# A change to a kernel

A Trainium2 kernel in Tile. Each change is traced through the code before it is run; then its result is given, and at the end why.

## The reference

~~~python
import numpy as np
def setup_inputs():
    N, E, D = 512, 65536, 1024
    return {
        "features": np.random.randn(N, D).astype(np.float32),
        "src": np.random.randint(0, N, size=(E,)).astype(np.int64),
        "dst": np.random.randint(0, N, size=(E,)).astype(np.int64),
        "w": np.random.randn(D, D).astype(np.float32),
    }
def reference(features, src, dst, w):
    N, D = features.shape
    src_feat = features[src]
    msg = src_feat @ w
    out = np.zeros((N, D), dtype=np.float32)
    np.add.at(out, dst, msg)
    return out.astype(np.float32)
import numpy as _np_drawn
_drawn = setup_inputs
def setup_inputs():
    _np_drawn.random.seed(125018694)
    return _drawn()
~~~

## The kernel

This version passes the check below.

~~~python
from contextlib import ExitStack
import concourse.bass as bass
import concourse.tile as tile
from concourse import bass_utils, mybir
from concourse._compat import with_exitstack
from concourse.masks import make_identity
F32 = mybir.dt.float32
F16 = mybir.dt.float16
BF16 = mybir.dt.bfloat16
F8 = mybir.dt.float8e5
F8E4 = mybir.dt.float8e4
I32 = mybir.dt.int32
I16 = mybir.dt.int16
U8 = mybir.dt.uint8
Alu = mybir.AluOpType
Act = mybir.ActivationFunctionType
DR = mybir.MatmulPerfMode.DoubleRow
P = 128
N = 512
D = 1024
E = 65536
NT = E // P
NS = N // P
ND = D // P
LANES = 4
KR = 32
KU = 25
HALVES = 2
HR = P // HALVES
BK = 4
BT = HALVES * BK
NB = NT // BT
WD, WS = 64, 32
NW = WS + WD
FAR = -(2.0 ** 39)
BITS = (2, 3, 4, 7, 8, 0)
CHUNKS = (32, 64, 96, 160, 160)
def count_in_full(ctx, tc, sb, ring, psum, raw, f_sb, w_sb, out):
    nc = tc.nc
    ident = sb.tile([P, P], F16, name="ident")
    make_identity(nc, ident[:])
    ft_sb = sb.tile([P, ND, NS, P], F16, name="ft_sb")
    h_sb = sb.tile([P, NS, D], F16, name="h_sb")
    for i in range(NS):
        ps = psum.tile([P, ND, P], F16, name="ft_ps", tag="bank")
        for m in range(ND):
            nc.tensor.transpose(ps[:, m, :], f_sb[:, i, m * P : (m + 1) * P], ident[:])
        nc.vector.tensor_copy(ft_sb[:, :, i, :], ps[:])
        for h in range(2):
            ps = psum.tile([P, 512], F32, name="h_ps", tag="bank")
            for m in range(ND):
                nc.tensor.matmul(
                    ps[:], ft_sb[:, m, i, :], w_sb[:, m, h * 512 : (h + 1) * 512], start=(m == 0), stop=(m == ND - 1)
                )
            nc.vector.tensor_copy(h_sb[:, i, h * 512 : (h + 1) * 512], ps[:])
    keys = sb.tile([P, 2, NT], I16, name="keys")
    low = sb.tile([P, NT], I16, name="low")
    bits = sb.tile([P, NT], I16, name="bits")
    nc.vector.tensor_copy(keys[:, 1, :], raw[:, 0, :, 0])
    nc.vector.tensor_copy(low[:], raw[:, 1, :, 0])
    nc.vector.tensor_scalar(keys[:, 0, :], low[:], 3, 7, op0=Alu.bitwise_and, op1=Alu.logical_shift_left)
    for m, right in ((384, 2), (28, 0), (96, 5)):
        nc.vector.tensor_scalar(bits[:], low[:], m, right, op0=Alu.bitwise_and, op1=Alu.logical_shift_right)
        nc.vector.tensor_tensor(keys[:, 0, :], keys[:, 0, :], bits[:], op=Alu.add)
    W = 4
    wide = sb.tile([P, N], I16, name="wide")
    nc.gpsimd.iota(wide[:], pattern=[[1, N]], base=0, channel_multiplier=0)
    zero = sb.tile([P, N], BF16, name="zero")
    nc.vector.memset(zero[:], 0.0)
    full = [psum.tile([P, N], F32, name=f"full{i}", tag="bank") for i in range(NS)]
    for i in range(NS):
        nc.tensor.matmul(full[i][:], zero[:, 0:P], zero[:], start=True, stop=False, skip_group_check=True)
    key = sb.tile([P, 2, W], I16, name="key")
    hot = sb.tile([P, 2, W, N], BF16, name="hot")
    with tc.For_i(0, NT, W) as t:
        nc.vector.tensor_copy(key[:, 0, :], keys[:, 0, bass.ds(t, W)])
        nc.vector.tensor_copy(key[:, 1, :], keys[:, 1, bass.ds(t, W)])
        for a in range(2):
            nc.vector.tensor_tensor(
                hot[:, a],
                wide[:].unsqueeze(1).broadcast_to([P, W, N]),
                key[:, a].unsqueeze(2).broadcast_to([P, W, N]),
                op=Alu.is_equal,
            )
        for u in range(W):
            for i in range(NS):
                nc.tensor.matmul(
                    full[i][:], hot[:, 0, u, i * P : (i + 1) * P], hot[:, 1, u, :],
                    start=False, stop=False, skip_group_check=True,
                )
    whole = sb.tile([P, N], I32, name="whole")
    part = sb.tile([P, N], I32, name="part")
    c16 = sb.tile([P, 2, NS, N], F16, name="c16")
    for i in range(NS):
        nc.tensor.matmul(full[i][:], zero[:, 0:P], zero[:], start=False, stop=True, skip_group_check=True)
        nc.vector.tensor_copy(whole[:], full[i][:])
        nc.vector.tensor_scalar(part[:], whole[:], 255, None, op0=Alu.bitwise_and)
        nc.vector.tensor_copy(c16[:, 0, i, :], part[:])
        nc.vector.tensor_scalar(part[:], whole[:], 8, None, op0=Alu.logical_shift_right)
        nc.vector.tensor_copy(c16[:, 1, i, :], part[:])
    for b in range(NS):
        o_sb = ring.tile([P, D], F32, name="o_full", tag="o_full", bufs=1)
        for h in range(2):
            ps = [psum.tile([P, 512], F32, name=f"part_ps{a}", tag="bank") for a in range(2)]
            for a in range(2):
                for i in range(NS):
                    nc.tensor.matmul(
                        ps[a][:], c16[:, a, i, b * P : (b + 1) * P], h_sb[:, i, h * 512 : (h + 1) * 512],
                        start=(i == 0), stop=(i == NS - 1),
                    )
            o = o_sb[:, h * 512 : (h + 1) * 512]
            nc.vector.tensor_copy(o, ps[0][:])
            nc.vector.scalar_tensor_tensor(o, ps[1][:], 256.0, o, op0=Alu.mult, op1=Alu.add)
        nc.sync.dma_start(out[b * P : (b + 1) * P, :], o_sb[:])
@with_exitstack
def kernel_body(
    ctx: ExitStack,
    tc: tile.TileContext,
    features: bass.AP,
    src: bass.AP,
    dst: bass.AP,
    w: bass.AP,
    out: bass.AP,
):
    nc = tc.nc
    sb = ctx.enter_context(tc.tile_pool(name="sb", bufs=1))
    ring = ctx.enter_context(tc.tile_pool(name="ring", bufs=4))
    acc = ctx.enter_context(tc.tile_pool(name="acc", bufs=1, space=bass.MemoryType.PSUM))
    psum = ctx.enter_context(tc.tile_pool(name="psum", bufs=6, space=bass.MemoryType.PSUM))
    order = ExitStack()
    order.enter_context(tc.manual_schedule())
    v = nc.vector
    raw = sb.tile([P, 2, NT, 4], I16, name="raw")
    src_v = src.rearrange("(p j) -> p j", p=P)
    dst_v = dst.rearrange("(p j) -> p j", p=P)
    for lo, hi in ((0, 32), (32, 128), (128, NT)):
        nc.sync.dma_start(raw[:, 0, lo:hi], dst_v[:, lo:hi].bitcast(I16))
        (nc.scalar if lo == 0 else nc.sync).dma_start(raw[:, 1, lo:hi], src_v[:, lo:hi].bitcast(I16))
    f_sb = sb.tile([P, NS, D], F16, name="f_sb")
    w_sb = sb.tile([P, ND, D], F16, name="w_sb")
    def load_f():
        for u in range(4):
            nc.gpsimd.dma_start(
                f_sb[32 * u : 32 * u + 32],
                features[128 * u : 128 * u + 128].rearrange("(k y i) d -> y k i d", k=4, i=NS),
            )
    def load_w(h):
        nc.gpsimd.dma_start(
            w_sb[:, 4 * h : 4 * h + 4, :],
            w[512 * h : 512 * h + 512, :].rearrange("(m p) d -> p m d", p=P),
        )
    row = sb.tile([P, 1], I16, name="row")
    nc.gpsimd.iota(row[:], pattern=[[0, 1]], base=0, channel_multiplier=1)
    shift = sb.tile([P, 5], I16, name="shift")
    nc.gpsimd.iota(shift[:], pattern=[[1, 5]], base=0, channel_multiplier=0)
    codes = sb.tile([P, 3, KR], BF16, name="codes")
    nc.gpsimd.memset(codes[:], 0.0)
    nc.gpsimd.memset(codes[:, 0, 10:11], FAR)
    nc.gpsimd.memset(codes[:, 1, 11:12], FAR)
    nc.gpsimd.memset(codes[:, 0:2, 22:23], 27.0 * 2.0**14)
    nc.gpsimd.memset(codes[:, 2, 23:24], -12.0 * 2.0**14)
    nc.gpsimd.memset(codes[:, 2, 24:25], 24.0 * 2.0**14)
    even = sb.tile([P, 2], F32, name="even")
    nc.gpsimd.memset(even[:], 0.0)
    for l in range(LANES):
        nc.gpsimd.memset(even[KR * l : KR * l + KR, l % 2 : l % 2 + 1], 1.0)
    ones = sb.tile([P, 1], F32, name="ones")
    nc.gpsimd.memset(ones[:], 1.0)
    feats = [sb.tile([P, max(CHUNKS) // BK, KR], I32, name=f"feat{a}") for a in range(2)]
    blank = sb.tile([P, P], BF16, name="blank")
    v.memset(blank[:], 0.0)
    for a in range(2):
        nc.scalar.copy(
            feats[a][:, :, KU:KR], blank[:].bitcast(I32)[:, 0:1].unsqueeze(2).broadcast_to([P, max(CHUNKS) // BK, KR - KU])
        )
    junk = psum.tile([P, 512], F32, name="junk", tag="bank")
    def warm(n):
        for _ in range(n):
            nc.tensor.matmul(
                junk[:], blank[0:HR, :], blank[0:HR, :].unsqueeze(1).broadcast_to([HR, 4, P]), start=True, stop=True
            )
    wbit = sb.tile([P, 5], I16, name="wbit")
    code_t = sb.tile([P, NW], BF16, name="code_t")
    code_2 = sb.tile([P, 2, NW], BF16, name="code_2")
    v.tensor_tensor(wbit[:], row[:].broadcast_to([P, 5]), shift[:], op=Alu.logical_shift_right)
    v.tensor_scalar(wbit[:], wbit[:], 1, None, op0=Alu.bitwise_and)
    for c in range(2):
        for o, x in (
            (codes[:, 0:2, c : c + 9 : 2], wbit[:].unsqueeze(1).broadcast_to([P, 2, 5])),
            (codes[:, 2, 12 + c : 12 + c + 9 : 2], wbit[:]),
        ):
            v.tensor_scalar(o, x, float(c), FAR, op0=Alu.is_equal, op1=Alu.mult)
    v.transpose(code_t[:], codes[:].rearrange("p g r -> p (g r)"))
    for a in range(2):
        v.tensor_scalar(code_2[:, a, :], code_t[:], even[:, a : a + 1], None, op0=Alu.mult)
    warm(8)
    todo = []
    ready = [0]
    credit = [0.0]
    def do():
        op, ns, z = todo.pop(0)
        op()
        credit[0] -= ns
        ready[0] = z or ready[0]
    def spend(ns):
        credit[0] += ns
        while todo and credit[0] >= todo[0][1]:
            do()
    def need(z):
        while ready[0] < z:
            do()
            credit[0] = max(credit[0], 0.0)
    def then(op, n, rate, z=None):
        todo.append((op, 70 + n * rate, z))
    raw8 = raw[:].rearrange("p a t x -> p a (t x)").bitcast(U8).rearrange("p a (t x) -> p a t x", x=8)
    pack = [sb.tile([P, 2, 2, max(CHUNKS) // BK, 2], I32, name=f"pack{a}") for a in range(2)]
    side = [sb.tile([P, max(CHUNKS) // BK, 2], I16, name=f"side{a}") for a in range(2)]
    rows = sb.tile([P, NT // BK, KR], I32, name="rows")
    rows8 = rows[:].rearrange("p g e -> p (g e)").bitcast(F8).rearrange("p (g e) -> p g e", e=P)
    def prep(a, lo, n):
        G = n // BK
        g0 = lo // BK
        feat = feats[a % 2][:, 0:G]
        f16 = feats[a % 2][:].rearrange("p g r -> p (g r)").bitcast(I16).rearrange("p (g r) -> p g r", r=2 * KR)[:, 0:G]
        x = pack[a % 2]
        x16 = x[:].rearrange("p h a g c -> p (h a g c)").bitcast(I16).rearrange(
            "p (h a g c) -> p h a g c", h=2, a=2, c=4)[:, :, :, 0:G]
        x8 = x[:].rearrange("p h a g c -> p (h a g c)").bitcast(U8).rearrange(
            "p (h a g c) -> p h a g c", h=2, a=2, c=8)[:, :, :, 0:G]
        w16 = side[a % 2][:, 0:G]
        def narrow(h):
            then(lambda: v.tensor_copy(
                x8[:, h, :, :, 0:4], raw8[:, :, lo : lo + n, h].rearrange("p a (g t) -> p a g t", t=BK)
            ), 2 * n, 0.52)
        def bit(q):
            left = 5 - BITS[q] % 8
            op = Alu.logical_shift_left if left >= 0 else Alu.logical_shift_right
            i = x16[:, BITS[q] // 8, 0:2 if q < 5 else 1]
            o = f16[:, :, 4 * q : 4 * q + 48].rearrange("p g (a z) -> p a g z", a=2)[:, :, :, 0:4] if q < 5 else f16[:, :, 20:24].unsqueeze(1)
            then(lambda: v.tensor_scalar(o, i, abs(left), 0x2020, op0=op, op1=Alu.bitwise_and), 2 * n if q < 5 else n, 0.26)
        def value(o, i, m, k):
            then(lambda: v.tensor_scalar(o, i, m, k, op0=Alu.bitwise_and, op1=Alu.bitwise_xor), n // 2, 0.26)
        dst, sr = x16[:, 0, 0, :, 0:2], x16[:, 0, 1, :, 0:2]
        narrow(0)
        narrow(1)
        value(f16[:, :, 44:46], dst, 0x6060, 0x0C0C)
        value(w16, dst, 0x0202, 0x0C0C)
        for h in range(2):
            then(lambda h=h: v.tensor_scalar(x16[:, h, :, :, 2:4], x16[:, h, :, :, 0:2], -1, None, op0=Alu.bitwise_xor), n, 0.26)
        value(f16[:, :, 46:48], sr, 0x6363, 0x0F0F)
        bit(0)
        bit(1)
        then(lambda: v.scalar_tensor_tensor(f16[:, :, 48:50], sr, 0x6060, w16, op0=Alu.bitwise_and, op1=Alu.bitwise_or), n // 2, 1.04)
        for q in range(2, 6):
            bit(q)
        step = 4 if a == 0 else 8
        for h in range(0, G, step):
            e = min(h + step, G)
            then(lambda h=h, e=e: v.transpose(
                rows[:, g0 + h : g0 + e].rearrange("p g r -> p (g r)"), feat[:, h:e].rearrange("p g r -> p (g r)")
            ), 32 * (e - h), 1.04, g0 + e)
    hot = [None] * NB
    def score(b):
        ps = [psum.tile([P, BK, NW], F32, name="score", tag="bank", padded_shape=[P, BK, 128]) for _ in range(HALVES)]
        for k in range(0, BK, 2):
            for a in range(HALVES):
                r = slice(HR * a, HR * a + HR)
                nc.tensor.matmul(
                    ps[a][:, k : k + 2, :], rows8[r, (b * BK + k) // 2, :], code_2[r], start=True, stop=True
                )
        return ps
    def clip(b, ps):
        hot[b] = []
        for a in range(HALVES):
            h = ring.tile([P, BK, NW], I32, name="hot", tag="hot", bufs=16)
            if (b % 5 in (0, 2) and a == 1):
                v.tensor_scalar(h[:], ps[a][:], 0.0, None, op0=Alu.max)
            else:
                nc.scalar.activation(h[:], ps[a][:], Act.Relu)
            hot[b].append(h)
        spend(400)
    cnt = [acc.tile([P, 256], F32, name=f"cnt{a}", tag=f"cnt{a}", padded_shape=[P, 512]) for a in range(HALVES)]
    begun = [False]
    def pair(o8, last):
        for a in range(HALVES):
            r = slice(HR * a, HR * a + HR)
            nc.tensor.matmul(
                cnt[a][:], o8[r, :, 4 * WD : 4 * NW], o8[r, :, 0 : 4 * WD], start=not begun[0], stop=last, perf_mode=DR
            )
        begun[0] = True
    def count(b):
        for t in range(HALVES):
            o8 = hot[b][t][:].rearrange("p k w -> p (k w)").bitcast(F8).rearrange("p (k c) -> p k c", k=BK)
            for k in range(0, BK, 2):
                pair(o8[:, k : k + 2], b == NB - 1 and t == HALVES - 1 and k == BK - 2)
    for a, n in enumerate(CHUNKS):
        prep(a, sum(CHUNKS[:a]), n)
    def before(b):
        return [c for c in range(NB) if min(c + (2 if c < 4 else 3), NB) == b]
    for b in range(NB + 1):
        for c in before(b):
            count(c)
        if b == NB:
            break
        need((b + 1) * BT // LANES)
        clip(b, score(b))
        warm((1 if b < 4 else 0))
        if b == 28:
            go = sb.tile([1, 1], I32, name="go")
            nc.gpsimd.tensor_copy(go[:], rows[0:1, ready[0] - 1, 0:1])
            load_f()
            load_w(0)
            load_w(1)
    v_i = sb.tile([P, 256], I32, name="v_i")
    dig_i = sb.tile([P, 2, NS, 256], I32, name="dig_i")
    sums = sb.tile([P, 3], F32, name="sums")
    spare = sb.tile([P, NS * 256], BF16, name="spare")
    def digit(j, i, c=slice(0, 256)):
        k = 3 * i + 12 * j
        if k == 21:
            v.tensor_scalar(dig_i[:, j, i, c], v_i[:, c], k, None, op0=Alu.logical_shift_right)
        else:
            v.tensor_scalar(dig_i[:, j, i, c], v_i[:, c], k, 7, op0=Alu.logical_shift_right, op1=Alu.bitwise_and)
    part = [sb.tile([P, P], F32, name=f"part{h}") for h in range(2)]
    half = (slice(0, P), slice(P, 256))
    for h, c in enumerate(half):
        nc.scalar.copy(part[h][:], cnt[0][:, c])
    for h, c in enumerate(half):
        v.tensor_tensor(v_i[:, c], part[h][:], cnt[1][:, c], op=Alu.add)
        digit(0, 0, c)
    digit(0, 1)
    whole = sb.tile([P, 256], F32, name="whole_f")
    for h, c in enumerate(half):
        v.tensor_tensor(whole[:, c], part[h][:], cnt[1][:, c], op=Alu.add)
    for i in range(2, NS):
        digit(0, i)
    for i in range(NS):
        digit(1, i)
    v.tensor_reduce(sums[:, 2:3], whole[:], axis=mybir.AxisListType.X, op=Alu.max)
    v.tensor_scalar(sums[:, 2:3], sums[:, 2:3], 2.0**24, 2.0**20, op0=Alu.is_ge, op1=Alu.mult)
    at_ps = [psum.tile([P, 512], F32, name=f"at{m}", tag="bank") for m in range(ND - 2)]
    at_ps += [acc.tile([P, 512], F32, name=f"at_last{a}", tag=f"cnt{a}") for a in range(2)]
    at_sb = sb.tile([P, ND, 2, 256], F16, name="at_sb")
    for j in range(2):
        c = slice(256 * j, 256 * j + 256)
        for i in range(NS):
            parts = [(m, 0, 256) for m in range(ND)]
            if i == j == 0:
                parts = [(m, lo, lo + P) for lo in (0, P) for m in range(ND - 2)] + parts[-2:]
            for m, lo, hi in parts:
                nc.tensor.matmul(
                    at_ps[m][:, 256 * j + lo : 256 * j + hi], f_sb[:, i, m * P : (m + 1) * P],
                    dig_i[:, j, i, lo:hi].bitcast(F8E4)[:, 0::4],
                    start=(i == j == lo == 0), stop=(i == NS - 1), skip_group_check=True,
                )
        for m in range(ND):
            if m % 2:
                v.tensor_scalar(at_sb[:, m, j, :].rearrange("p (u k y) -> p u k y", y=8, k=4), at_ps[m][:, c].rearrange("p (u y k) -> p u k y", y=8, k=4), 2.0**9, None, op0=Alu.mult)
            else:
                nc.scalar.activation(at_sb[:, m, j, :].rearrange("p (u k y) -> p u k y", y=8, k=4), at_ps[m][:, c].rearrange("p (u y k) -> p u k y", y=8, k=4), Act.Copy, scale=2.0**9)
        nc.scalar.activation(
            spare[:], dig_i[:, j].rearrange("p i c -> p (i c)"), Act.Copy, accum_out=sums[:, j : j + 1]
        )
    out_v = out.rearrange("(p j b) d -> j b p d", j=2, b=2)
    flag = sb.tile([1, 1], I32, name="flag")
    rs = sb.tile([P, 1], F32, name="rs")
    for n, (j, b) in enumerate(((0, 0), (0, 1), (1, 0), (1, 1))):
        for lo, hi in ((0, 512), (512, 1024)) if n < 3 else ((0, 512), (512, 768), (768, 896), (896, 1024)):
            ps = psum.tile([P, hi - lo], F32, name="o_ps", tag="bank", padded_shape=[P, 512])
            for m in range(ND):
                nc.tensor.matmul(
                    ps[:], at_sb[:, m, j, b * P : (b + 1) * P], w_sb[:, m, lo:hi], start=(m == 0), stop=(m == ND - 1)
                )
            o_sb = ring.tile([P, hi - lo], F32, name="o_sb", tag="o_sb", bufs=6, padded_shape=[P, 512])
            on_act = lo in (0, 768)
            (nc.scalar.copy if on_act else v.tensor_copy)(o_sb[:], ps[:])
            (nc.scalar if lo == 768 else nc.sync).dma_start(out_v[j, b, :, lo:hi], o_sb[:])
        if n == 0:
            v.tensor_reduce(rs[:], sums[:], axis=mybir.AxisListType.X, op=Alu.add)
        if n == 1:
            tot_ps = psum.tile([1, 1], F32, name="tot_ps", tag="bank", padded_shape=[P, 512])
            nc.tensor.matmul(tot_ps[:], rs[:], ones[:], start=True, stop=True)
            v.tensor_scalar(flag[:], tot_ps[:], float(E), None, op0=Alu.not_equal)
    order.close()
    over = nc.values_load(flag[0:1, 0:1], min_val=0, max_val=1)
    with tc.If(over > 0):
        count_in_full(ctx, tc, sb, ring, psum, raw, f_sb, w_sb, out)
_INS = ['features', 'src', 'dst', 'w']
_OUTS = [((512, 1024), 'float32')]
def kernel(**inputs):
    import numpy as _np
    import concourse.bacc as _bacc
    import concourse.tile as _tile
    from concourse import mybir as _mybir
    from concourse.bass_utils import run_bass_kernel_spmd as _run
    nc = _bacc.Bacc("TRN2", target_bir_lowering=False, num_devices=1)
    arrays, args = {}, []
    for name in _INS:
        a = _np.ascontiguousarray(inputs[name])
        if a.dtype.kind in "iu":
            a = a.astype(_np.int64)
        arrays[f"in_{name}_dram"] = a
        args.append(nc.dram_tensor(f"in_{name}_dram", a.shape, _mybir.dt.from_np(a.dtype), kind="ExternalInput").ap())
    for i, (shape, dtype) in enumerate(_OUTS):
        dt = _mybir.dt.from_np(_np.dtype(dtype))
        args.append(nc.dram_tensor(f"out_{i}_dram", shape, dt, kind="ExternalOutput").ap())
    with _tile.TileContext(nc) as tc:
        kernel_body(tc, *args)
    r = _run(nc, [arrays], core_ids=[0])
    got = tuple(r.results[0][f"out_{i}_dram"] for i in range(len(_OUTS)))
    return got[0]
~~~

## The check

Each version is built for the chip and then run in the instruction-level simulator with its race detector on. The run must end, and the outputs must be finite and agree with the reference within bounds. A version can fail by a data race, a semaphore race, a deadlock, NaN or inf, wrong values, a read of memory that it has not written, or a refusal by the build. The simulator fills memory that was never written with NaN and refuses most reads of bytes that still belong to an earlier tile. Tile gives a tile its slot at its first write; tiles of one tag take their slots in the order in which the code first writes them, while other ready work may be reordered; a deadlock over slots is found when the kernel is built.

## Change 1, to the kernel above

~~~diff
--- before.py
+++ after.py
@@ -25,16 +25,16 @@
 LANES = 4
 KR = 32
 KU = 25
-HALVES = 2
-HR = P // HALVES
 BK = 4
-BT = HALVES * BK
-NB = NT // BT
+SIZES = (2, 3, 3) + (5,) * 24
+NB = len(SIZES)
+MOST = 5
+FIRST = [sum(SIZES[:b]) for b in range(NB + 1)]
 WD, WS = 64, 32
 NW = WS + WD
 FAR = -(2.0 ** 39)
 BITS = (2, 3, 4, 7, 8, 0)
-CHUNKS = (32, 64, 96, 160, 160)
+CHUNKS = (32, 60, 100, 160, 160)
 def count_in_full(ctx, tc, sb, ring, psum, raw, f_sb, w_sb, out):
     nc = tc.nc
     ident = sb.tile([P, P], F16, name="ident")
@@ -125,8 +125,9 @@
     nc = tc.nc
     sb = ctx.enter_context(tc.tile_pool(name="sb", bufs=1))
     ring = ctx.enter_context(tc.tile_pool(name="ring", bufs=4))
-    acc = ctx.enter_context(tc.tile_pool(name="acc", bufs=1, space=bass.MemoryType.PSUM))
-    psum = ctx.enter_context(tc.tile_pool(name="psum", bufs=6, space=bass.MemoryType.PSUM))
+    banks = ExitStack()
+    acc = banks.enter_context(tc.tile_pool(name="acc", bufs=1, space=bass.MemoryType.PSUM))
+    psum = banks.enter_context(tc.tile_pool(name="psum", bufs=1, space=bass.MemoryType.PSUM))
     order = ExitStack()
     order.enter_context(tc.manual_schedule())
     v = nc.vector
@@ -160,10 +161,6 @@
     nc.gpsimd.memset(codes[:, 0:2, 22:23], 27.0 * 2.0**14)
     nc.gpsimd.memset(codes[:, 2, 23:24], -12.0 * 2.0**14)
     nc.gpsimd.memset(codes[:, 2, 24:25], 24.0 * 2.0**14)
-    even = sb.tile([P, 2], F32, name="even")
-    nc.gpsimd.memset(even[:], 0.0)
-    for l in range(LANES):
-        nc.gpsimd.memset(even[KR * l : KR * l + KR, l % 2 : l % 2 + 1], 1.0)
     ones = sb.tile([P, 1], F32, name="ones")
     nc.gpsimd.memset(ones[:], 1.0)
     feats = [sb.tile([P, max(CHUNKS) // BK, KR], I32, name=f"feat{a}") for a in range(2)]
@@ -173,15 +170,16 @@
         nc.scalar.copy(
             feats[a][:, :, KU:KR], blank[:].bitcast(I32)[:, 0:1].unsqueeze(2).broadcast_to([P, max(CHUNKS) // BK, KR - KU])
         )
-    junk = psum.tile([P, 512], F32, name="junk", tag="bank")
+    cnt = [acc.tile([P, 512], F32, name=f"cnt{l}", tag=f"cnt{l}") for l in range(LANES)]
+    seen = [0] * LANES
     def warm(n):
         for _ in range(n):
             nc.tensor.matmul(
-                junk[:], blank[0:HR, :], blank[0:HR, :].unsqueeze(1).broadcast_to([HR, 4, P]), start=True, stop=True
+                cnt[3][:, 256:512], blank[3 * KR : P, :], blank[3 * KR : P, :].unsqueeze(1).broadcast_to([KR, 2, P]),
+                start=seen[3] == 0, stop=True, skip_group_check=True,
             )
     wbit = sb.tile([P, 5], I16, name="wbit")
     code_t = sb.tile([P, NW], BF16, name="code_t")
-    code_2 = sb.tile([P, 2, NW], BF16, name="code_2")
     v.tensor_tensor(wbit[:], row[:].broadcast_to([P, 5]), shift[:], op=Alu.logical_shift_right)
     v.tensor_scalar(wbit[:], wbit[:], 1, None, op0=Alu.bitwise_and)
     for c in range(2):
@@ -191,9 +189,7 @@
         ):
             v.tensor_scalar(o, x, float(c), FAR, op0=Alu.is_equal, op1=Alu.mult)
     v.transpose(code_t[:], codes[:].rearrange("p g r -> p (g r)"))
-    for a in range(2):
-        v.tensor_scalar(code_2[:, a, :], code_t[:], even[:, a : a + 1], None, op0=Alu.mult)
-    warm(8)
+    warm(16)
     todo = []
     ready = [0]
     credit = [0.0]
@@ -260,52 +256,53 @@
                 rows[:, g0 + h : g0 + e].rearrange("p g r -> p (g r)"), feat[:, h:e].rearrange("p g r -> p (g r)")
             ), 32 * (e - h), 1.04, g0 + e)
     hot = [None] * NB
-    def score(b):
-        ps = [psum.tile([P, BK, NW], F32, name="score", tag="bank", padded_shape=[P, BK, 128]) for _ in range(HALVES)]
-        for k in range(0, BK, 2):
-            for a in range(HALVES):
-                r = slice(HR * a, HR * a + HR)
-                nc.tensor.matmul(
-                    ps[a][:, k : k + 2, :], rows8[r, (b * BK + k) // 2, :], code_2[r], start=True, stop=True
-                )
+    def lane(l):
+        return slice(KR * l, KR * l + KR)
+    def score(b, l):
+        n = SIZES[b]
+        ps = psum.tile([P, n, NW], F32, name=f"score{l}", tag=f"bank{l}", padded_shape=[P, n, 512 // n])
+        for k in range(n):
+            nc.tensor.matmul(ps[:, k, :], rows8[lane(l), FIRST[b] + k, :], code_t[lane(l)], start=True, stop=True)
         return ps
-    def clip(b, ps):
-        hot[b] = []
-        for a in range(HALVES):
-            h = ring.tile([P, BK, NW], I32, name="hot", tag="hot", bufs=16)
-            if (b % 5 in (0, 2) and a == 1):
-                v.tensor_scalar(h[:], ps[a][:], 0.0, None, op0=Alu.max)
-            else:
-                nc.scalar.activation(h[:], ps[a][:], Act.Relu)
-            hot[b].append(h)
+    def clip(b, l, ps):
+        if l == 0:
+            hot[b] = ring.tile([P, LANES, SIZES[b], NW], I32, name="hot", tag="hot", padded_shape=[P, LANES, MOST, NW], bufs=4)
+        h = hot[b][:, l]
+        if (b > 3 and (l == 3 or (l == 1 and b % 3 == 0))):
+            v.tensor_scalar(h, ps[:], 0.0, None, op0=Alu.max)
+        else:
+            nc.scalar.activation(h, ps[:], Act.Relu)
         spend(400)
-    cnt = [acc.tile([P, 256], F32, name=f"cnt{a}", tag=f"cnt{a}", padded_shape=[P, 512]) for a in range(HALVES)]
-    begun = [False]
-    def pair(o8, last):
-        for a in range(HALVES):
-            r = slice(HR * a, HR * a + HR)
-            nc.tensor.matmul(
-                cnt[a][:], o8[r, :, 4 * WD : 4 * NW], o8[r, :, 0 : 4 * WD], start=not begun[0], stop=last, perf_mode=DR
-            )
-        begun[0] = True
-    def count(b):
-        for t in range(HALVES):
-            o8 = hot[b][t][:].rearrange("p k w -> p (k w)").bitcast(F8).rearrange("p (k c) -> p k c", k=BK)
-            for k in range(0, BK, 2):
-                pair(o8[:, k : k + 2], b == NB - 1 and t == HALVES - 1 and k == BK - 2)
+    def count(q, l):
+        b, h, k = q
+        o8 = hot[b][:].rearrange("p l k w -> p l (k w)").bitcast(F8).rearrange("p l (k c) -> p l k c", k=SIZES[b])
+        o8 = o8[lane(l), 2 * h : 2 * h + 2, k]
+        nc.tensor.matmul(
+            cnt[l][:, 0:256], o8[:, :, 4 * WD : 4 * NW], o8[:, :, 0 : 4 * WD],
+            start=seen[l] == 0, stop=seen[l] == NT // 2 - 1, perf_mode=DR, skip_group_check=True,
+        )
+        seen[l] += 1
     for a, n in enumerate(CHUNKS):
         prep(a, sum(CHUNKS[:a]), n)
-    def before(b):
-        return [c for c in range(NB) if min(c + (2 if c < 4 else 3), NB) == b]
-    for b in range(NB + 1):
-        for c in before(b):
-            count(c)
-        if b == NB:
-            break
-        need((b + 1) * BT // LANES)
-        clip(b, score(b))
+    def pairs(b):
+        return [(b, h, k) for h in range(2) for k in range(SIZES[b])]
+    for b in range(NB + 2):
+        todo_c = pairs(b - 2) if b >= 2 else []
+        if b < NB:
+            need(FIRST[b + 1])
+        at = [0] * LANES
+        steps = len(todo_c)
+        for l in range(LANES):
+            if b < NB:
+                clip(b, l, score(b, l))
+            upto = steps * (l + 1) // LANES
+            for x in range(LANES):
+                y = min(steps, upto + (1 if x <= l else -1)) if l < LANES - 1 else steps
+                while at[x] < y:
+                    count(todo_c[at[x]], x)
+                    at[x] += 1
         warm((1 if b < 4 else 0))
-        if b == 28:
+        if b == 10:
             go = sb.tile([1, 1], I32, name="go")
             nc.gpsimd.tensor_copy(go[:], rows[0:1, ready[0] - 1, 0:1])
             load_f()
@@ -321,32 +318,35 @@
             v.tensor_scalar(dig_i[:, j, i, c], v_i[:, c], k, None, op0=Alu.logical_shift_right)
         else:
             v.tensor_scalar(dig_i[:, j, i, c], v_i[:, c], k, 7, op0=Alu.logical_shift_right, op1=Alu.bitwise_and)
-    part = [sb.tile([P, P], F32, name=f"part{h}") for h in range(2)]
+    part = [[sb.tile([P, P], F32, name=f"part{l}{h}") for h in range(2)] for l in range(LANES)]
+    whole = sb.tile([P, 256], F32, name="whole_f")
     half = (slice(0, P), slice(P, 256))
     for h, c in enumerate(half):
-        nc.scalar.copy(part[h][:], cnt[0][:, c])
+        for l in (0, 2):
+            nc.scalar.copy(part[l][h][:], cnt[l][:, c])
     for h, c in enumerate(half):
-        v.tensor_tensor(v_i[:, c], part[h][:], cnt[1][:, c], op=Alu.add)
+        for l in (1, 3):
+            v.tensor_tensor(part[l][h][:], part[l - 1][h][:], cnt[l][:, c], op=Alu.add)
+        v.tensor_tensor(v_i[:, c], part[1][h][:], part[3][h][:], op=Alu.add)
         digit(0, 0, c)
     digit(0, 1)
-    whole = sb.tile([P, 256], F32, name="whole_f")
     for h, c in enumerate(half):
-        v.tensor_tensor(whole[:, c], part[h][:], cnt[1][:, c], op=Alu.add)
+        nc.gpsimd.tensor_tensor(whole[:, c], part[1][h][:], part[3][h][:], op=Alu.add)
     for i in range(2, NS):
         digit(0, i)
     for i in range(NS):
         digit(1, i)
     v.tensor_reduce(sums[:, 2:3], whole[:], axis=mybir.AxisListType.X, op=Alu.max)
     v.tensor_scalar(sums[:, 2:3], sums[:, 2:3], 2.0**24, 2.0**20, op0=Alu.is_ge, op1=Alu.mult)
-    at_ps = [psum.tile([P, 512], F32, name=f"at{m}", tag="bank") for m in range(ND - 2)]
-    at_ps += [acc.tile([P, 512], F32, name=f"at_last{a}", tag=f"cnt{a}") for a in range(2)]
+    at_ps = [psum.tile([P, 512], F32, name=f"at{m}", tag=f"bank{m}") for m in range(4)]
+    at_ps += [acc.tile([P, 512], F32, name=f"at_last{l}", tag=f"cnt{l}") for l in range(4)]
     at_sb = sb.tile([P, ND, 2, 256], F16, name="at_sb")
     for j in range(2):
         c = slice(256 * j, 256 * j + 256)
         for i in range(NS):
             parts = [(m, 0, 256) for m in range(ND)]
             if i == j == 0:
-                parts = [(m, lo, lo + P) for lo in (0, P) for m in range(ND - 2)] + parts[-2:]
+                parts = [(m, lo, lo + P) for lo in (0, P) for m in range(4)] + parts[-4:]
             for m, lo, hi in parts:
                 nc.tensor.matmul(
                     at_ps[m][:, 256 * j + lo : 256 * j + hi], f_sb[:, i, m * P : (m + 1) * P],
@@ -364,9 +364,13 @@
     out_v = out.rearrange("(p j b) d -> j b p d", j=2, b=2)
     flag = sb.tile([1, 1], I32, name="flag")
     rs = sb.tile([P, 1], F32, name="rs")
+    turn = 0
     for n, (j, b) in enumerate(((0, 0), (0, 1), (1, 0), (1, 1))):
         for lo, hi in ((0, 512), (512, 1024)) if n < 3 else ((0, 512), (512, 768), (768, 896), (896, 1024)):
-            ps = psum.tile([P, hi - lo], F32, name="o_ps", tag="bank", padded_shape=[P, 512])
+            ps = (psum if turn < 4 else acc).tile(
+                [P, hi - lo], F32, name="o_ps", tag=f"bank{turn}" if turn < 4 else f"cnt{turn - 4}", padded_shape=[P, 512]
+            )
+            turn = (turn + 1) % 8
             for m in range(ND):
                 nc.tensor.matmul(
                     ps[:], at_sb[:, m, j, b * P : (b + 1) * P], w_sb[:, m, lo:hi], start=(m == 0), stop=(m == ND - 1)
@@ -378,10 +382,12 @@
         if n == 0:
             v.tensor_reduce(rs[:], sums[:], axis=mybir.AxisListType.X, op=Alu.add)
         if n == 1:
-            tot_ps = psum.tile([1, 1], F32, name="tot_ps", tag="bank", padded_shape=[P, 512])
+            tot_ps = acc.tile([1, 1], F32, name="tot_ps", tag="cnt3", padded_shape=[P, 512])
             nc.tensor.matmul(tot_ps[:], rs[:], ones[:], start=True, stop=True)
             v.tensor_scalar(flag[:], tot_ps[:], float(E), None, op0=Alu.not_equal)
     order.close()
+    banks.close()
+    psum = ctx.enter_context(tc.tile_pool(name="psum_full", bufs=6, space=bass.MemoryType.PSUM))
     over = nc.values_load(flag[0:1, 0:1], min_val=0, max_val=1)
     with tc.If(over > 0):
         count_in_full(ctx, tc, sb, ring, psum, raw, f_sb, w_sb, out)
~~~

### Trace

1. The hunks, in order.
- Constants: `HALVES`, `HR`, `BT` go; `SIZES`, `FIRST`, `MOST` come; `CHUNKS` becomes 32, 60, 100, 160, 160.
- Pools: `acc` and `psum` enter an `ExitStack` named `banks`; `psum` has `bufs=1`.
- `even` and `code_2` go; scores read `code_t`.
- `junk` goes; `cnt` is four [P,512] tiles, and `warm` writes `cnt[3][:, 256:512]`.
- `score`, `clip`, `count` work per lane; `hot` is one [P,4,n,96] I32 tile, `bufs=4`.
- The main loop has 29 trips; loads start at b = 10.
- Tail: eight `part` tiles; `whole` is added on GpSimd.
- `at_ps` uses bank0..3 and cnt0..3; `o_ps` rotates by `turn`; `tot_ps` uses cnt3.
- `banks.close()`, then pool `psum_full` with six buffers.

2. Sizes. `SIZES` sums to 2+3+3+5*24 = 128, which is NT/BK, the groups in `rows`. NB = 27 and FIRST[27] = 128. `CHUNKS` sums to 512, with G = 8, 15, 25, 40, 40, summing to 128. All are multiples of BK, so `"p a (g t) -> p a g t"` splits evenly. The transposes for G = 15 cover 0-8 and 8-15; for G = 25 they end with 24-25, a 32-column block. Buffers are sized for 160/4 = 40. `need(FIRST[b+1])` for b = 0 needs 2, and the first transpose gives 4; the last needs 128, and the last prep gives g0+e = 88+40 = 128. The queue cannot run dry first.

3. PSUM space. Four `cnt` tags and four `bank{l}` tags with one buffer each are 8 banks. A score tile pads to n*(512//n): 512, 510 or 510 floats, at most one bank. With n = 5, k = 4 the output starts at 4*102 = 408 floats and ends at 504, inside the bank. It closes.

4. Do the scores still mean the same? Formerly `code_2` zeroed the odd or even lane in a 64-row contraction. Now K = 32 and `rows8[lane(l), FIRST[b] + k, :]` meets `code_t[lane(l)]`. `v.transpose` works in 32x32 blocks, so each quadrant of `code_t` holds its own codes. `wbit` takes bits 0..4 of the partition, which repeat every 32, so all four lanes hold the same codes. Rows 25..31 of feats are filled with zero by `nc.scalar.copy`, and `codes` is zero there. The 32-row contraction equals one masked slot of the old one.

5. Operand legality at partition 96. The Trainium skill, TensorE page, gives row tiles at 0/32/64/96 determined by the operands' start partitions. Lane 3 starts at 96 and has 32 rows. Whether the builder wants an explicit position is not visible in the printed lines. This stays a residual build risk, not a finding.

6. Two row tiles in one bank? The PSUM page says TensorE writes from different row tiles into one bank collide. Score l writes only `bank{l}` from rows of lane l. Count l writes only `cnt[l]` from the same lane. `warm` reads `blank[3 * KR : P, :]`, lane 3, and writes `cnt[3]`, whose other user is count lane 3. So each bank sees one row tile during the loop. The full-height `at` matmuls come only after readers have emptied the old tenants, through the slot wait.

7. `has_written` in `cnt[3]`. Sixteen warms, then those at b = 0 and 1, have `start=seen[3] == 0` true. At b = 2, counting of block 0 begins: the first count on lane 3 has start true and clears the bank. It overwrites columns 0..255. Warms at the ends of b = 2 and b = 3 have start false; columns 256..511 have clear bits, so they overwrite with zero, then add zero. They never clear the counts. Had start stayed true, counts would be lost; `start=seen[3] == 0` closes this.

8. Completeness of counts. `pairs(b)` gives 2*n items, each executed for four lanes x. b = 2: steps = 4; l = 0 gives upto 1, lane 0 reaches 2, others 0; l = 1 gives upto 2, lanes 0 and 1 reach 3, others 1; l = 3 sets y = steps, all reach 4. b = 12: steps = 10, upto 2, 5, 7, then all 10; a y of 1 is merely a lower bound. b = 27 and 28 count blocks 25 and 26 without scores. Per lane total = 2*128 = 256 = NT//2, so `stop` is true exactly at the last. Each pair of token tiles (lanes 2h and 2h+1, group k) is contracted over all four quadrants by the four x, so the sum over `cnt` covers all 128 tokens.

9. Operand of DoubleRow. `hot[b]` as [P,4,n*96] int32 bitcast to fp8 gives the last axis n*384, split with k = SIZES[b]. The selection `[lane(l), 2h:2h+2, k]` is [32,2,384]; stationary columns 256..383 are 128 wide, moving 0..255. The pair step is 1920 bytes if the padding sets strides, or 384*n otherwise; both are multiples of 16. Is an unread pad touched for n = 2? The rearrange merges only k and w, so the padded step stays on l, and no pad byte is read. How the builder bitcasts a three-dimensional view is not printed; the last axis is contiguous, so nothing shown prevents it.

10. Slots and deadlock. Hot block b is first written by clip(b,0) and needs block b-4 released; block b-4 was last read by counts in trip b-2, earlier in every queue. `score(b,l)` needs clip(b-1,l) to have emptied `bank{l}`, also earlier. No cycle. All four lanes of block b-2 are written in trip b-2 before counts read them in trip b. Within one trip, clips on ACT and DVE read different tiles in different banks.

11. Tail arithmetic. ACT copies cnt0 and cnt2; DVE forms part1 = part0+cnt1 and part3 = part2+cnt3 with one PSUM input each. `v_i` adds two SBUF tiles, both starting at partition 0. `nc.gpsimd.tensor_tensor(whole[:, c], part[1][h][:], part[3][h][:])` touches SBUF only. Integers below 2^24 add exactly in fp32, and larger totals still trip `is_ge`. Every part is written under its name before its read.

12. The `at` tiles. For i = j = 0, m 0..3 do lo = 0 with start true, then lo = 128 with start false onto cleared bits. `parts[-4:]` is m 4..7 with 256 columns and start true. For j = 1, columns 256..511 have clear bits and are overwritten, then accumulated. All eight m are covered.

13. Output rotation: n = 0 uses bank0, bank1; n = 1 bank2, bank3, then `tot_ps` on cnt3; n = 2 cnt0, cnt1; n = 3 cnt2, cnt3, bank0, bank1. Each previous tenant is read by an instruction already issued, so no slot waits on later work. `tot_ps` is read by `v.tensor_scalar(flag...)` before cnt3 is reused.

14. Pools. `order` closes before `banks`, in nesting order, and `banks` was entered after `sb` and `ring`. Then six banks fit in eight. `count_in_full` gets the new `psum`; its largest live set is four `full` plus two `part_ps`, six buffers.

15. SBUF: hot grows from 24,576 to 30,720 bytes and `part` from 1,024 to 4,096, while `code_2` leaves. The main body totals about 130,500 bytes and the fallback about 47,400, near 178,000 against roughly 212,992. Space is ample.

16. Weighing. The riskiest new access is `warm` sharing the bank of `cnt[3]`; `start=seen[3] == 0` and the lane-3 operand close it. What remains is builder acceptance of a row tile at partition 96 and of the 3-D bitcast, neither contradicted by a printed line. The forecast is a pass, with a refusal by the build as the main alternative.

Verdict before the run: it passes the check (chance of passing: 77 in 100).

### Result

The version passed the check.

## Why change 1 passed

A near version deadlocked:

~~~text
DeadlockException: Deadlock detected!
Tile score0_139 (needed by I-140, InstMatmult from kernel.py::263) is waiting for a slot of tag 'bank0' of pool 'psum' (bufs=1); all of that tag's slots are held by junk_97.
If the tiles on a line above must be live at the same time, raise bufs= for their tag or give some of them another tag.
  line 413, in kernel: with _tile.TileContext(nc) as tc:
~~~

From that version to this one:

~~~diff
--- before.py
+++ after.py
@@ -171,9 +171,11 @@
             feats[a][:, :, KU:KR], blank[:].bitcast(I32)[:, 0:1].unsqueeze(2).broadcast_to([P, max(CHUNKS) // BK, KR - KU])
         )
-    junk = psum.tile([P, 512], F32, name="junk", tag="bank0")
+    cnt = [acc.tile([P, 512], F32, name=f"cnt{l}", tag=f"cnt{l}") for l in range(LANES)]
+    seen = [0] * LANES
     def warm(n):
         for _ in range(n):
             nc.tensor.matmul(
-                junk[:], blank[0:KR, :], blank[0:KR, :].unsqueeze(1).broadcast_to([KR, 4, P]), start=True, stop=True
+                cnt[3][:, 256:512], blank[3 * KR : P, :], blank[3 * KR : P, :].unsqueeze(1).broadcast_to([KR, 2, P]),
+                start=seen[3] == 0, stop=True, skip_group_check=True,
             )
     wbit = sb.tile([P, 5], I16, name="wbit")
@@ -188,5 +190,5 @@
             v.tensor_scalar(o, x, float(c), FAR, op0=Alu.is_equal, op1=Alu.mult)
     v.transpose(code_t[:], codes[:].rearrange("p g r -> p (g r)"))
-    warm(8)
+    warm(16)
     todo = []
     ready = [0]
@@ -272,6 +274,4 @@
             nc.scalar.activation(h, ps[:], Act.Relu)
         spend(400)
-    cnt = [acc.tile([P, 256], F32, name=f"cnt{l}", tag=f"cnt{l}", padded_shape=[P, 512]) for l in range(LANES)]
-    seen = [0] * LANES
     def count(q, l):
         b, h, k = q
@@ -279,6 +279,6 @@
         o8 = o8[lane(l), 2 * h : 2 * h + 2, k]
         nc.tensor.matmul(
-            cnt[l][:], o8[:, :, 4 * WD : 4 * NW], o8[:, :, 0 : 4 * WD],
-            start=seen[l] == 0, stop=seen[l] == NT // 2 - 1, perf_mode=DR,
+            cnt[l][:, 0:256], o8[:, :, 4 * WD : 4 * NW], o8[:, :, 0 : 4 * WD],
+            start=seen[l] == 0, stop=seen[l] == NT // 2 - 1, perf_mode=DR, skip_group_check=True,
         )
         seen[l] += 1
~~~

The easiest place to break is the slot of `tag="bank0"`. `psum` now has `bufs=1`, so a long-lived tile there shuts out every `score0` tile. In the near version `junk` took that slot with `tag="bank0"` at the first `warm`. `warm((1 if b < 4 else 0))` still wrote it after `score(0, 0)`, so its release came after a score that needed the slot. The message says this: `score0_139` waits for `bank0` of `psum`, held by `junk_97`. The rule is the message's: one slot per tag, held until its tile's last use. The kernel before the change also had `junk`, but its `bank` tag had six buffers, so scores took others.

The passing version drops `junk`; `warm` writes `cnt[3][:, 256:512]`, a tile that lives through the loop anyway. During the loop each `bank{l}` then holds only score tiles, each released by its own clip.

Sharing the bank brings its own risk. By the PSUM page of the Trainium skill, a start clears the written-bits of the whole bank in the quadrants written. `start=seen[3] == 0` is false for the warms of b = 2 and 3, which follow the first counts, so those counts keep their bits. `blank[3 * KR : P, :]` keeps `warm` on the row tile of count lane 3.

On a chip. No chip run of this version is shown, and a pass in the simulator leaves that open.

The trace in hindsight. The forecast was right. Steps 7 and 10 decided it: the start flag in `cnt[3]`, and score slots that wait only on clips already issued. The trace noted "`junk` goes" in step 1 but did not ask what a long-lived tile on a one-buffer tag would do, the fault the near version shows. Step 14 gives the fallback a live set of six; in the order written every `full` tile is read into `c16` before the first `part_ps` is written, so the six buffers suffice all the more. The pass settles, for build and simulator, the doubts in steps 5 and 9: row tiles at partition 96 and the bitcast of the 3-D view, both left resting on unseen builder behaviour. Step 14's fallback values are unchecked if the flag stayed zero; that path is not run as far as the output shows.

To carry over. When a shared tag of several buffers is split into one-buffer tags, check every tile still written inside the loop against the next tenant of its tag. If it moves into an accumulator's bank, check its start flag and its row tile.
